# Attention epilogue: adding the two value halves before the transpose, stacking two finished units into one transpose, and the scratch tiles this moves

A Trainium2 kernel in Tile, reviewed for correctness before it was run.

## The reference

~~~python
import math
import jax, jax.numpy as jnp
from jax import lax
import numpy as np
D_MODEL = 1024
BATCH = 1
SEQ = 2048
DEPTH = 1
EPS = 1e-6
Q_BLOCK = 128
MLA_HEADS = 8
MLA_NOPE_DIM = 64
MLA_ROPE_DIM = 32
MLA_V_DIM = 64
Q_LORA_RANK = 256
KV_LORA_RANK = 128
ROPE_THETA = 10000.0
MLA_QK_DIM = MLA_NOPE_DIM + MLA_ROPE_DIM
SB_HEADS = 8
SB_HEAD_DIM = 64
MLA_WIDTH = MLA_HEADS * MLA_V_DIM
SB_WIDTH = SB_HEADS * SB_HEAD_DIM
MIX_WIDTH = MLA_WIDTH + SB_WIDTH
IN_SPLITS = (Q_LORA_RANK, KV_LORA_RANK, MLA_ROPE_DIM, SB_WIDTH, SB_WIDTH, SB_WIDTH)
IN_PROJ_WIDTH = sum(IN_SPLITS)
IN_SPLIT_POINTS = tuple(int(v) for v in np.cumsum(IN_SPLITS)[:-1])
D_FF = ((8 * D_MODEL + 3 * 256 - 1) // (3 * 256)) * 256
kernel_name = "hymba_mla_stickbreaking_swiglu"
def rmsnorm(x, g):
    xf = x.astype(jnp.float32)
    y = xf * lax.rsqrt(jnp.mean(xf * xf, axis=-1, keepdims=True) + EPS)
    return (y * g.astype(jnp.float32)).astype(x.dtype)
def rope_tables(positions, dim):
    inv_freq = ROPE_THETA ** (-jnp.arange(0, dim, 2, dtype=jnp.float32) / dim)
    ang = positions.astype(jnp.float32)[:, :, None] * inv_freq[None, None, :]
    return jnp.cos(ang)[:, None], jnp.sin(ang)[:, None]
def apply_rope(x, cos, sin):
    xf = x.astype(jnp.float32)
    x1, x2 = jnp.split(xf, 2, axis=-1)
    out = jnp.concatenate([x1 * cos - x2 * sin, x2 * cos + x1 * sin], axis=-1)
    return out.astype(x.dtype)
def to_query_blocks(q):
    b, h, s, d = q.shape
    return q.reshape(b, h, s // Q_BLOCK, Q_BLOCK, d).transpose(2, 0, 1, 3, 4)
def from_query_blocks(o):
    nb, b, h, qb, d = o.shape
    return o.transpose(1, 2, 0, 3, 4).reshape(b, h, nb * qb, d)
def mla_causal_attention(q, k, v):
    seq = q.shape[2]
    scale = 1.0 / math.sqrt(q.shape[-1])
    kf = k.astype(jnp.float32)
    vf = v.astype(jnp.float32)
    k_pos = jnp.arange(seq)
    nb = seq // Q_BLOCK
    def block(args):
        i, qb = args
        s = jnp.einsum("bhqd,bhkd->bhqk", qb.astype(jnp.float32), kf) * scale
        q_pos = i * Q_BLOCK + jnp.arange(Q_BLOCK)
        causal = k_pos[None, :] <= q_pos[:, None]
        p = jax.nn.softmax(jnp.where(causal, s, -jnp.inf), axis=-1)
        return jnp.einsum("bhqk,bhkd->bhqd", p, vf)
    o = lax.map(block, (jnp.arange(nb), to_query_blocks(q)))
    return from_query_blocks(o).astype(q.dtype)
def stick_breaking_attention(q, k, v):
    seq = q.shape[2]
    scale = 1.0 / math.sqrt(q.shape[-1])
    kf = k.astype(jnp.float32)
    vf = v.astype(jnp.float32)
    k_pos = jnp.arange(seq)
    nb = seq // Q_BLOCK
    def block(args):
        i, qb = args
        z = jnp.einsum("bhqd,bhkd->bhqk", qb.astype(jnp.float32), kf) * scale
        q_pos = i * Q_BLOCK + jnp.arange(Q_BLOCK)
        strict = k_pos[None, :] < q_pos[:, None]
        log_beta = jax.nn.log_sigmoid(z)
        log_one_minus = jnp.where(strict, jax.nn.log_sigmoid(-z), 0.0)
        suffix = lax.cumsum(log_one_minus, axis=3, reverse=True) - log_one_minus
        a = jnp.where(strict, jnp.exp(log_beta + suffix), 0.0)
        return jnp.einsum("bhqk,bhkd->bhqd", a, vf)
    o = lax.map(block, (jnp.arange(nb), to_query_blocks(q)))
    return from_query_blocks(o).astype(q.dtype)
def split_heads(t, n_heads):
    b, s, _ = t.shape
    return t.reshape(b, s, n_heads, -1).transpose(0, 2, 1, 3)
def merge_heads(t):
    b, h, s, d = t.shape
    return t.transpose(0, 2, 1, 3).reshape(b, s, h * d)
def setup_inputs(seed: int = 0) -> dict:
    key = jax.random.key(seed)
    ks = jax.random.split(key, 20)
    f32 = jnp.float32
    def w(k, shape, fan_in):
        return jax.random.normal(k, shape, f32) * (fan_in ** -0.5)
    def gain(k, shape):
        return 1.0 + 0.02 * jax.random.normal(k, shape, f32)
    x = jax.random.normal(ks[0], (BATCH, SEQ, D_MODEL), f32)
    positions = jnp.broadcast_to(jnp.arange(SEQ, dtype=jnp.int32), (BATCH, SEQ))
    return {
        "x": x,
        "positions": positions,
        "norm_mix": gain(ks[1], (DEPTH, D_MODEL)),
        "w_in": w(ks[2], (DEPTH, D_MODEL, IN_PROJ_WIDTH), D_MODEL),
        "q_latent_norm": gain(ks[3], (DEPTH, Q_LORA_RANK)),
        "w_uq": w(ks[4], (DEPTH, Q_LORA_RANK, MLA_HEADS * MLA_QK_DIM), Q_LORA_RANK),
        "kv_latent_norm": gain(ks[5], (DEPTH, KV_LORA_RANK)),
        "w_ukv": w(ks[6], (DEPTH, KV_LORA_RANK, MLA_HEADS * (MLA_NOPE_DIM + MLA_V_DIM)), KV_LORA_RANK),
        "out_norm_mla": gain(ks[7], (DEPTH, MLA_WIDTH)),
        "out_norm_sb": gain(ks[8], (DEPTH, SB_WIDTH)),
        "w_o": w(ks[9], (DEPTH, MIX_WIDTH, D_MODEL), MIX_WIDTH),
        "norm_ffn": gain(ks[10], (DEPTH, D_MODEL)),
        "w_gate": w(ks[11], (DEPTH, D_MODEL, D_FF), D_MODEL),
        "w_up": w(ks[12], (DEPTH, D_MODEL, D_FF), D_MODEL),
        "w_down": w(ks[13], (DEPTH, D_FF, D_MODEL), D_FF),
        "norm_final": gain(ks[14], (D_MODEL,)),
    }
def reference(x, positions, norm_mix, w_in, q_latent_norm, w_uq, kv_latent_norm,
              w_ukv, out_norm_mla, out_norm_sb, w_o, norm_ffn, w_gate, w_up,
              w_down, norm_final):
    b, s, _ = x.shape
    cos, sin = rope_tables(positions, MLA_ROPE_DIM)
    h = x
    for l in range(DEPTH):
        u = rmsnorm(h, norm_mix[l])
        proj = jnp.einsum("bsd,de->bse", u, w_in[l])
        c_q, c_kv, k_r, q_sb, k_sb, v_sb = jnp.split(proj, IN_SPLIT_POINTS, axis=-1)
        q = split_heads(jnp.einsum("bsr,re->bse", rmsnorm(c_q, q_latent_norm[l]), w_uq[l]), MLA_HEADS)
        q_nope, q_rope = q[..., :MLA_NOPE_DIM], q[..., MLA_NOPE_DIM:]
        q_rope = apply_rope(q_rope, cos, sin)
        kv = split_heads(jnp.einsum("bsr,re->bse", rmsnorm(c_kv, kv_latent_norm[l]), w_ukv[l]), MLA_HEADS)
        k_nope, v_mla = kv[..., :MLA_NOPE_DIM], kv[..., MLA_NOPE_DIM:]
        k_rope = apply_rope(k_r[:, None], cos, sin)
        q_mla = jnp.concatenate([q_nope, q_rope], axis=-1)
        k_mla = jnp.concatenate([k_nope, jnp.broadcast_to(k_rope, (b, MLA_HEADS, s, MLA_ROPE_DIM))], axis=-1)
        o_mla = merge_heads(mla_causal_attention(q_mla, k_mla, v_mla))
        o_sb = merge_heads(stick_breaking_attention(
            split_heads(q_sb, SB_HEADS), split_heads(k_sb, SB_HEADS), split_heads(v_sb, SB_HEADS)))
        merged = jnp.concatenate([rmsnorm(o_mla, out_norm_mla[l]), rmsnorm(o_sb, out_norm_sb[l])], axis=-1)
        h = h + jnp.einsum("bse,ed->bsd", merged, w_o[l])
        f = rmsnorm(h, norm_ffn[l])
        gate = jnp.einsum("bsd,df->bsf", f, w_gate[l])
        up = jnp.einsum("bsd,df->bsf", f, w_up[l])
        h = h + jnp.einsum("bsf,fd->bsd", jax.nn.silu(gate) * up, w_down[l])
    return rmsnorm(h, norm_final)
_drawn_inputs = setup_inputs
def setup_inputs(seed=0):
    import zlib
    import numpy as np
    out = dict(_drawn_inputs(seed))
    spreads = {}
    factors = {'q_latent_norm': 5.724,
     'out_norm_mla': 5.268,
     'out_norm_sb': 5.517,
     'norm_ffn': 5.206,
     'norm_final': 2.876}
    for name, (base, spread) in spreads.items():
        noise = np.random.default_rng([zlib.crc32(name.encode()), seed]).standard_normal(out[name].shape)
        drawn = base * np.exp(spread * noise) if base else spread * noise
        out[name] = __import__('jax').numpy.asarray(drawn.astype(out[name].dtype))
    for name, factor in factors.items():
        out[name] = (out[name] * factor).astype(out[name].dtype)
    return out
~~~

## The kernel before

This version passed the check below.

Parts that the change does not touch are left out, as marked.

~~~python
import heapq
import itertools
import math
import re
from contextlib import ExitStack
import concourse.bass as bass
import concourse.tile as tile
from concourse import mybir
from concourse._compat import with_exitstack
from concourse.masks import make_identity
F32 = mybir.dt.float32
F32R = mybir.dt.float32r
I32 = mybir.dt.int32
AF = mybir.ActivationFunctionType
ALU = mybir.AluOpType
AX = mybir.AxisListType
PSUM = bass.MemoryType.PSUM
DRAM = bass.MemoryType.DRAM
P = 128
T = 2048
D = 1024
NT = T // P
KC = D // P
TB = 512
NB = T // TB
BT = TB // P
H = 8
NOPE = 64
ROPE = 32
QR = 256
KVR = 128
VD = 64
QK = NOPE + ROPE
SBW = 512
W_LAT = QR + KVR + ROPE
FF = 2816
NF = FF // P
EPS = 1e-6
NEG = -float(2.0 ** 100)
MAGIC = 12582912.0
RANGE = 4096.0
# ... lines 42 to 44 left out
SW = 1024
S_B = 2
TP_B = 2
O_B = 1
KV_BUFS = 2
P_BUFS = 6
PH_BUFS = 2
W_BUFS = 5
RAW_BUFS = 3
AD_BUFS = 6
H_BUFS = 3
SG_BUFS = 4
NT_BUFS = 2
SWAP_SPAN = 0.5
AHEAD = 10
RT_BUFS = 3
SLACK = 0.0
PORT_WAIT = 100.0
DMA_ISSUE = 500.0
DMA_RATE = 300.0
DMA_DONE = 2000.0
NORM_LATE = 1
OS_ON = 'AA'
PENDING = 1
EARLY = 2
COPY_ON = 'VA'
A2_RANK = 1.0
A3_RANK = 2.0
F_RANKS = (2, 1.5, 2)
PROJECTS = ('L S0 S1 M Q0 S4 S5 K0 Q1 K1 S7 S6 Q2 K2 S2 Q3 K3 V0 R0 R1 V1 T0 R2 V2 T1 U0 R3 V3 T2 T3 V4 V6 U2 U3 V5 U1 V7 S3', 'S0 L S1 M S2 S3 Q0 S4 S5 Q1 K0 K1 Q2 S7 S6 K2 Q3 K3 R0 V0 R1 V1 T0 R2 V2 R3 V3 T3 U0 V4 T1 T2 U2 V7 U1 V5 U3 V6', 'S0 L S1 M Q0 S4 S5 K0 Q1 K1 S7 K3 S6 Q2 K2 R0 V0 Q3 R1 V1 T0 R2 T1 S2 S3 V2 R3 V3 T2 U0 V4 V5 T3 U1 V6 U2 V7 U3', 'L S0 S2 D D S1 M S3 S4 Q0 S5 K0 D Q1 K1 D K2 D D D Q2 S7 Q3 D K3 D R0 V0 R2 R1 V1 T0 V2 T1 R3 U0 T3 V3 V4 T2 V5 U1 U2 V6 U3 V7 D S6')
# ... lines 75 to 77 left out
H_AT = (5, 5, 8, 8)
# ... lines 79 to 83 left out
ORDER = (("P", 0), ("P", 1, {}, P1_RANK), ("A", 0, {}, A0_RANK), ("P", 2, {}, P2_RANK), ("A", 1, {}, A1_RANK), ("P", 3, {0: "D0"}, P3_RANK), ("A", 2, {}, A2_RANK), ("A", 3, {}, A3_RANK), ("F", 0, {D1_AT: "D1"}, F_RANKS[0]), ("F", 1, {D2_AT: "D2", D3_AT: "D3", H_AT: "H"}, F_RANKS[1]), ("F", (2, 3), {}, F_RANKS[2]))
ACC_FIRST = 3
ATT_FIRST = 0
DENSE_FIRST = 0
RANKS = (1, 0, 0, 2)
# ... lines 89 to 156 left out
class Plan:
    BANKS = 8
    ENGINES = ("tensor", "scalar", "vector", "gpsimd", "sync")
    HOP = {("tensor", "scalar"): 200.0, ("tensor", "vector"): 200.0, ("tensor", "tensor"): 0.0,
# ... lines 161 to 257 left out
    def order(self):
# ... lines 259 to 318 left out
        while len(result) < len(tasks) or events:
# ... lines 320 to 392 left out
            if not events:
                if len(result) < len(tasks):
                    raise RuntimeError("the plan is stuck")
                break
# ... lines 397 to 420 left out
    def issue(self, nc):
        def real(v):
# ... lines 423 to 425 left out
            if b.real is None:
                how = {} if not b.pool.managed else {"bufs": 1} if b.pool.psum else {"bufs": b.bufs}
                b.real = b.pool.pool.tile(b.shape, b.dtype, tag=f"bank{b.slot}" if b.pool.psum else b.tag, name=b.name,
# ... lines 429 to 435 left out
def layer(ctx, tc, x, positions, inv_freq, norm_mix, w_in, q_latent_norm, w_uq,
# ... lines 437 to 441 left out
    const = ctx.enter_context(tc.tile_pool(name="const", bufs=1))
    dram = ctx.enter_context(tc.tile_pool(name="dram", bufs=1, space=DRAM))
    diagonal = const.tile([P, 512], F32, name="diagonal")
    nc.vector.memset(diagonal[:, :512 - P], 0.0)
    ident = diagonal[:, 512 - P:]
    make_identity(nc, ident)
    identr = const.tile([P, P], F32R, name="identr")
    nc.vector.tensor_copy(identr, ident)
    mask = const.tile([P, P], F32R, name="mask")
    with tc.tile_pool(name="init", bufs=1) as init:
        maskf = init.tile([P, P], F32, name="maskf")
        nc.gpsimd.memset(maskf, 0.0)
        nc.gpsimd.affine_select(out=maskf, in_=maskf, compare_op=ALU.is_ge, fill=NEG, base=0,
                                pattern=[[-1, P]], channel_multiplier=1)
        nc.vector.tensor_copy(mask, maskf)
    halfpi = const.tile([P, 1], F32, name="halfpi")
    nc.vector.memset(halfpi, math.pi / 2)
    minus_half = const.tile([P, 2 * BT], F32, name="minus_half")
# ... lines 460 to 463 left out
    def scratch(shape, name, dt=F32):
        return store.tile(shape, dt, name=name)
# ... lines 466 to 474 left out
    def rstd_chain(pool, ss, n, dim, rs):
        v = pool.tile([P, n], F32, tag="rc_v", name="rc_v")
        plan.vector.tensor_scalar(v, ss, 1.0 / dim, EPS, op0=ALU.mult, op1=ALU.add)
        plan.gpsimd.tensor_tensor(out=rs, in0=v, in1=minus_half[:, :n], op=ALU.pow)
    def split_ps(ps, hi, lo, gain=None):
        if gain is None:
            plan.scalar.activation(hi, ps, AF.Copy)
            plan.vector.tensor_tensor(out=lo, in0=ps, in1=f32(hi), op=ALU.subtract)
        else:
# ... lines 484 to 486 left out
    def split_w(raw, hi, lo):
        plan.scalar.activation(hi, raw, AF.Copy)
        plan.vector.tensor_tensor(out=lo, in0=raw, in1=f32(hi), op=ALU.subtract)
    def mm3(ps, sh, sl, mh, ml, start, stop):
        plan.tensor.matmul(ps, lhsT=sh, rhs=mh, start=start, stop=False)
        plan.tensor.matmul(ps, lhsT=sh, rhs=ml, start=False, stop=False)
        plan.tensor.matmul(ps, lhsT=sl, rhs=mh, start=False, stop=stop)
    with ExitStack() as s:
        def planned(name, bufs):
            p = PlanPool(plan, s.enter_context(tc.tile_pool(name=name, bufs=bufs)), bufs)
            p.psum = False
            return p
        krp = planned("b_kr", 1)
        kv = planned("b_kv", KV_BUFS)
        qp = planned("b_q", 2)
        pp = planned("b_p", P_BUFS)
        wk = planned("b_wk", 2)
        st = planned("b_st", 3)
        psum = s.enter_context(tc.tile_pool(name="psum", bufs=1, space=PSUM))
        sp, tp, op, accp = [PlanPool(plan, psum, n) for n in (S_B, TP_B, O_B, None)]
        for p in (sp, tp, op, accp):
            p.psum = True
        SC_M = 1.0 / math.sqrt(QK)
        SC_S = 1.0 / math.sqrt(NOPE)
        kr = krp.tile([P, T], F32R, name="kr")
        rope_c = krp.tile([P, NT, ROPE // 2], F32, name="rope_c")
        rope_s = krp.tile([P, NT, ROPE // 2], F32, name="rope_s")
        def load_k(h, d_k, c0, w):
            k = kv.tile([P, SW], F32, tag="k", name="k")
# ... lines 516 to 518 left out
        def load_v(h, d_v, c0, w):
            v = kv.tile([P, SW // P, P], F32, tag="v", name="v")
            plan.sync.dma_start(v[:, :w // P, :], d_v[h, :, c0 // P:(c0 + w) // P, :])
            return v.bitcast(F32R)
        def load_q(h, b, d_q, g):
            res = []
            r0 = (h % 2) * 64
            for i in range(2):
                q = qp.tile([P, TB], F32, tag=f"q{i}", name=f"q{i}")
# ... lines 528 to 531 left out
        def scores(ps, k0, n, last, lhs):
            for i, (l, r, base) in enumerate(lhs):
                plan.tensor.matmul(ps[:, :n], lhsT=l, rhs=r[:, k0 - base:k0 - base + n], start=i == 0,
                                 stop=i == len(lhs) - 1 and not last)
            if last:
                plan.tensor.matmul(ps[:, n - P:n], lhsT=identr, rhs=mask, start=False, stop=True)
        def pieces(b, r, c0):
            nk = (b * BT + r + 1) * P
            end = min(nk, c0 + SW)
            return [(k0, min(512, end - k0), k0 + 512 >= nk) for k0 in range(c0, end, 512)]
        def mix(ot, r0, rows, v, c0, first=True, last=True):
            at = [{k0 // P + i: p[:, i * P:(i + 1) * P] for p, k0, n in row for i in range(n // P)} for row in rows]
            js = sorted(at[1])
            for ja in js[::2]:
                pair = [(j, [r for r in range(2) if j in at[r]]) for j in js if ja <= j < ja + 2]
                n = sum(len(rs) for _, rs in pair) * P
                pt = tp.tile([P, TB], F32, tag="tp", name="pt")
                x = 0
                for j, rs in pair:
                    for r in rs:
                        plan.tensor.transpose(pt[:, x:x + P], at[r][j], ident)
                        x += P
                ph = wk.tile([P, TB], F32R, tag="ph", name="ph", bufs=PH_BUFS)
                pl = wk.tile([P, TB], F32R, tag="pl", name="pl", bufs=PH_BUFS)
                split_ps(pt[:, :n], ph[:, :n], pl[:, :n])
                for half in (ph, pl):
                    x = 0
                    for j, rs in pair:
                        w = len(rs) * P
                        o0 = (r0 + rs[0]) * P
                        plan.tensor.matmul(ot[:, o0:o0 + w], lhsT=v[:, j - c0 // P, :], rhs=half[:, x:x + w],
                                           start=first and r0 == 0 and j == js[0] and half is ph,
                                           stop=last and r0 > 0 and j == js[-1] and half is pl)
                        x += w
        def mla_row(r, b, c0, k, q, mx, sm):
            rs_ = slice(r * P, (r + 1) * P)
            lhs = [(q[0][:, rs_], k, c0), (q[1][:, rs_], k, c0), (q[2][:, rs_], kr, 0)]
            m2 = wk.tile([P, 2], F32, tag="m2", name="m2", bufs=3)
            pss, res = [], []
            m = mx[:, r:r + 1]
            for i, (k0, n, last) in enumerate(pieces(b, r, c0)):
                ps = sp.tile([P, 512], F32, tag="s", name="ps_s")
                scores(ps, k0, n, last, lhs)
                plan.vector.reduce_max(out=m2[:, i:i + 1], in_=ps[:, :n], axis=AX.X)
                pss.append((ps, k0, n))
            if len(pss) == 2:
                plan.vector.tensor_scalar(m, m2[:, 0:1], m2[:, 1:2], -SC_M, op0=ALU.max, op1=ALU.mult)
            else:
                plan.vector.tensor_scalar(m, m2[:, 0:1], -SC_M, None, op0=ALU.mult)
            for i, (ps, k0, n) in enumerate(pss):
                p = pp.tile([P, 512], F32, tag="p", name="p")
# ... lines 583 to 585 left out
        def sb_row(r, b, c0, k, q, carry, carry_out):
# ... lines 587 to 590 left out
            tb = wk.tile([P, SW + 1], F32, tag="tb", name="tb", bufs=NT_BUFS)
            res = []
            for k0, n, last in reversed(parts):
                a = k0 - c0
                p = pp.tile([P, 512], F32, tag="p", name="p")
                ps = sp.tile([P, 512], F32, tag="s", name="ps_s")
# ... lines 597 to 608 left out
                else:
                    plan.vector.tensor_tensor_scan(tb[:, a:a + n][:, ::-1], rev, other, tb[:, a + n:a + n + 1],
                                                 op0=ALU.mult, op1=ALU.bypass)
                plan.gpsimd.tensor_tensor(out=p[:, :n], in0=p[:, :n], in1=tb[:, a + 1:a + n + 1], op=ALU.mult)
                res.append((p, k0, n))
            if carry_out is not None:
                plan.vector.tensor_copy(carry_out[:, r:r + 1], tb[:, 0:1])
            return res
        def wide(ap):
            return ap.unsqueeze(2).broadcast_to([P, BT, VD])
        class Unit:
            def __init__(self, g, h, b, prev):
# ... lines 621 to 625 left out
                if g == 0:
                    qr = qp.tile([P, TB], F32, tag="qr", name="qr")
                    plan.sync.dma_start(qr, d_qr[h, :, b * TB:(b + 1) * TB])
                    self.q.append(qr.bitcast(F32R))
            def rows(self, c0, k, v):
                self.c0, self.v, self.p = c0, v, []
                if self.g == 0:
                    self.mx = st.tile([P, BT], F32, tag="mx", name="mx")
                    self.sm = st.tile([P, 2, BT], F32, tag="sm", name="sm")
                    return [lambda r=r: mla_row(r, self.b, c0, k, self.q, self.mx, self.sm) for r in range(BT)]
                carry = self.prev.co if self.prev else None
                self.co = st.tile([P, BT], F32, tag="carry", name="carry") if c0 else None
                return [lambda r=r: sb_row(r, self.b, c0, k, self.q, carry, self.co) for r in range(BT)]
            def add(self, r, res):
                self.p.append(res)
                if r % 2:
                    more = self.g == 1 and self.prev is not None
                    if r == 1:
                        self.ot = self.prev.ot if more else op.tile([P, TB], F32, tag="ot", name="ot")
                    mix(self.ot, r - 1, self.p[-2:], self.v, self.c0, not more, not self.g or not self.c0)
                if r == BT - 1 and not (self.g and self.c0):
                    self.finish()
            def finish(self):
                os_ = wk.tile([P, TB], F32, tag="ph", name="os", bufs=PH_BUFS)
                if OS_ON[self.g] == "A":
                    plan.scalar.activation(os_, self.ot, AF.Copy)
                else:
                    plan.vector.tensor_copy(os_, self.ot)
                pt = tp.tile([P, BT, 2 * VD], F32, tag="tp", name="po")
                for r in range(BT):
                    plan.tensor.transpose(pt[:, r], os_[:, r * P:(r + 1) * P], ident)
                po = st.tile([P, BT, VD], F32, tag="po", name="po", bufs=3)
                plan.scalar.activation(po, pt[:, :, :VD], AF.Copy)
                plan.vector.tensor_tensor(out=po, in0=pt[:, :, VD:], in1=po, op=ALU.add)
                if not self.g:
                    if len(self.p[0]) == 2:
                        plan.vector.tensor_tensor(out=self.sm[:, 0], in0=self.sm[:, 0], in1=self.sm[:, 1], op=ALU.add)
                    self.sm = self.sm[:, 0]
                if self.c0:
                    self.o1 = po
                    return
                o = None if self.g else wk.tile([P, BT, VD], F32, tag="o", name="o")
                if self.g:
                    o = po
                else:
                    den = st.tile([P, BT], F32, tag="den", name="den")
                    if not self.prev:
                        plan.vector.reciprocal(den, self.sm)
                        plan.vector.tensor_tensor(out=o, in0=po, in1=wide(den), op=ALU.mult)
                    else:
                        o1, m1, s1 = self.prev.o1, self.prev.mx, self.prev.sm
                        top = st.tile([P, BT], F32, tag="top", name="top")
                        f = st.tile([P, 2, BT], F32, tag="f", name="f")
# ... lines 679 to 682 left out
                        plan.vector.tensor_tensor(out=den, in0=f[:, 0], in1=self.sm, op=ALU.mult)
                        plan.vector.tensor_tensor(out=top, in0=f[:, 1], in1=s1, op=ALU.mult)
                        plan.vector.tensor_tensor(out=den, in0=den, in1=top, op=ALU.add)
                        plan.vector.reciprocal(top, den)
                        for i in range(2):
                            plan.vector.tensor_tensor(out=f[:, i], in0=f[:, i], in1=top, op=ALU.mult)
                        plan.gpsimd.tensor_tensor(out=o1, in0=o1, in1=wide(f[:, 1]), op=ALU.mult)
                        plan.vector.tensor_tensor(out=o, in0=po, in1=wide(f[:, 0]), op=ALU.mult)
                        plan.vector.tensor_tensor(out=o, in0=o, in1=o1, op=ALU.add)
                c = self.g * 512 + self.h * VD
                plan.sync.dma_start(d_o[self.b][:, c:c + VD].rearrange("(t p) d -> p t d", p=P), o)
        pending = []
        def step(unit, c0, k, v):
            for r, row in enumerate(unit.rows(c0, k, v)):
                res = row()
                if len(pending) > PENDING:
                    pending.pop(0)()
                pending.append(lambda r=r, res=res: unit.add(r, res))
        def attention(b):
            for h in range(H):
# ... lines 703 to 711 left out
        def acc_tile(shape, dtype, name, pair=False):
            tile_ = accp.tile(shape, dtype, tag="acc", name=name)
# ... lines 714 to 725 left out
        hp = planned("c_h", H_BUFS)
        ew = planned("c_wk", 2)
        def transposed(src, gain, cs=range(KC), tags=t_tags):
            hs, ls = [], []
            n = len(src) * P
            for c in cs:
                ps = acc_tile([P, TB], F32, "ps_t")
                for t, x_t in enumerate(src):
                    k = c if x_t.shape[1] == D else c - cs[0]
                    plan.tensor.transpose(ps[:, t * P:(t + 1) * P], x_t[:, k * P:(k + 1) * P], ident)
                if len(tags) == KC:
                    pool, tag = tags[c]
                    both = pool.tile([P, 2, n], F32R, tag=tag, name="thl")
                    a, z = both[:, 0], both[:, 1]
                else:
                    a, z = [pool.tile([P, n], F32R, tag=tag, name=f"t{s}")
# ... lines 742 to 746 left out
        def weights(src, shape, parts=2):
            raw = wr.tile(shape, F32, tag="raw", name="raw")
            if isinstance(src, list):
                for i, part in enumerate(src):
                    plan.sync.dma_start(raw[:, i], part)
            else:
# ... lines 753 to 755 left out
            for i in range(parts):
                a = wp.tile([P, n] + shape[2:], F32R, tag="hi", name="whi")
                z = wp.tile([P, n] + shape[2:], F32R, tag="lo", name="wlo")
# ... lines 759 to 761 left out
        def squares(src, to):
            junk = cc.tile([P, 512], mybir.dt.bfloat16, tag="junk", name="junk")
            plan.scalar.activation(junk[:, :src.shape[-1]], src, AF.Square, accum_out=to)
        rfs = [small.tile([P, BT], F32, tag=f"rf{b}", name="rf", bufs=1) for b in range(NB)]
        def out_proj(b):
            steps = []
            for hf in range(2):
                res = {}
                def load(hf=hf, res=res):
                    ss = small.tile([P, 2, 2], F32, tag="sd", name="sd")
                    res["o"] = [[None, None], [None, None]]
                    for g in range(2):
                        for t in range(2):
                            r0 = (hf * 2 + t) * P
                            o = ad.tile([P, 512], F32, tag="ad", name="od")
# ... lines 777 to 779 left out
                    rs = small.tile([P, 2, 2], F32, tag="rd", name="rd")
# ... lines 781 to 785 left out
                def turn(g, hf=hf, res=res):
# ... lines 787 to 789 left out
                    if g == 0:
                        res["sf"] = small.tile([P, 2, 2], F32, tag="sf", name="sf")
                def project_out(q, hf=hf, res=res):
# ... lines 793 to 795 left out
                    for t in range(2):
                        x_t = ad.tile([P, 512], F32, tag="ad", name="hx")
# ... lines 798 to 819 left out
        def ffn_input(b, tags):
            res = ([], [])
            def half(g):
                hs = []
                for t in range(BT):
                    ht = ad.tile([P, 512], F32, tag="ad", name="ht")
# ... lines 826 to 828 left out
                for to, new in zip(res, transposed(hs, g_ffn, range(g * 4, g * 4 + 4), tags)):
                    to.extend(new)
            return res, [lambda: half(0), lambda: half(1)]
        def down(accs, order, hts, dws):
            for at in order:
                for dh in range(2):
                    ds_ = slice(dh * 512, (dh + 1) * 512)
                    for n in at:
                        ts_ = slice(n % BT * P, (n % BT + 1) * P)
                        ps = acc_tile([P, 512], F32, "ps_d")
# ... lines 839 to 844 left out
        def load_accs(blocks):
            accs = []
            for n, b in enumerate(blocks):
                for t in range(BT):
                    pool, tag = (apool, f"acc{t}") if n == 0 else (kv, "kv"[t % 2])
                    a = pool.tile([P, D], F32, tag=tag, name="acc")
# ... lines 851 to 853 left out
        def last_norm(blocks, accs, order):
            pool, tag = (kv, "v") if blocks == [1] else (wr, "raw")
            gfin = pool.tile([P, D], F32, tag=tag, name="gfin")
            plan.sync.dma_start(gfin, norm_final.unsqueeze(0).broadcast_to([P, D]))
            for n in order:
                a = accs[n]
                so = small.tile([P, 2], F32, tag="so", name="so")
# ... lines 861 to 863 left out
                ro = small.tile([P, 1], F32, tag="ro", name="ro")
# ... lines 865 to 868 left out
        def ffn(b, between):
            fh, fl = sources[b]
            def gate_up(c):
# ... lines 872 to 879 left out
                hh = hp.tile([P, TB], F32R, tag="hh", name="hh")
                hl = hp.tile([P, TB], F32R, tag="hl", name="hl")
                sg = ew.tile([P, TB], F32, tag="sg", name="sg", bufs=SG_BUFS)
                plan.scalar.activation(sg, pss[0], AF.Sigmoid)
                plan.vector.tensor_tensor(out=sg, in0=pss[0], in1=sg, op=ALU.mult)
                plan.vector.tensor_tensor(out=sg, in0=pss[1], in1=sg, op=ALU.mult)
                plan.scalar.activation(hh, sg, AF.Copy)
                plan.gpsimd.tensor_tensor(out=hl, in0=sg, in1=f32(hh), op=ALU.subtract)
                return [(hh, hl)]
            accs = []
# ... lines 890 to 899 left out
        SEVEN = {1: ((0, 0, 1, 1, 1), (0, 0, 1, 1, 1)), 2: ((1, 0, 1, 1, 1), (0, 0)), 3: ((0, 0), (0, 1, -1, 1, 1)),
                 4: ((1, 1), (1, 0, -1, 0, 0)), 5: ((0, 0, 1, 0, 1), (1, 1)), 6: ((1, 0, -1, 0, 0), (0, 0, 1, 0, 1)),
                 7: ((0, 1, -1, 1, 1), (1, 0, 1, 1, 1))}
        def place(pool, tag, n):
            bufs = {"rt": RT_BUFS, "ph": PH_BUFS, "pl": PH_BUFS}.get(tag)
            return pool.tile([P, n], F32R, tag=tag, name="fop", bufs=bufs)
        def fop_places():
            one = ([[(pp, "p")]] * P_BUFS + [[(qp, t)] for t in ("q0", "q1", "qr")] * 2 +
                   [[(wk, t)] for t in ("ph", "pl")] * PH_BUFS)
            for _ in range(NT_BUFS):
                two = wk.tile([P, 2, TB], F32R, tag="tb", name="fop", bufs=NT_BUFS)
                one += [two[:, 0], two[:, 1]]
            return one
        def pair_input(blocks):
            ops = {m: ([], []) for m in SEVEN}
            places = fop_places()
            kept = []
            def view(at):
                if isinstance(at, View):
                    return [(slice(0, TB), at)]
                n = TB // len(at)
                return [(slice(i * n, (i + 1) * n), place(pool, tag, n)) for i, (pool, tag) in enumerate(at)]
            def split(x, hi, lo):
                for sl, h in hi:
                    plan.scalar.activation(h, x[:, sl], AF.Copy)
                cuts = hi if len(hi) > len(lo) else lo
                for sl, _ in cuts:
                    h, l = [to[0][1][:, sl] if len(to) < len(cuts) else dict((str(a), v) for a, v in to)[str(sl)]
                            for to in (hi, lo)]
                    plan.vector.tensor_tensor(out=l, in0=x[:, sl], in1=f32(h), op=ALU.subtract)
            def chunk(j):
# ... lines 931 to 933 left out
                for n, b in enumerate(blocks):
                    for t2 in range(0, BT, 2):
                        ht = ad.tile([P, 2, 2, P], F32, tag="ad", name="ht")
# ... lines 937 to 942 left out
                if j % 2 == 0:
                    kept.append(kv.tile([P, 2, TB], F32, tag="k", name="x21"))
                v0, v1 = [kv.tile([P, 2, TB], F32, tag="v", name="xs") for _ in range(2)]
                x11, x12, x21, x22, s6 = v0[:, 0], v0[:, 1], kept[-1][:, j % 2], v1[:, 0], v1[:, 1]
                for g, n, x in ((0, 0, x11), (0, 1, x12), (1, 0, x21), (1, 1, x22)):
                    ps = acc_tile([P, TB], F32, "ps_t")
                    for t in range(BT):
                        plan.tensor.transpose(ps[:, t * P:(t + 1) * P], hts[n, t][:, g], ident)
                    plan.scalar.activation(x, ps, AF.Identity, scale=g_ffn[:, j + 4 * g:j + 4 * g + 1])
                for m, x, sums in ((2, x11, ()), (5, x22, ((s6, x11, x12, ALU.add),)), (6, s6, ()),
# ... lines 953 to 959 left out
            def rest():
                for j in range(4):
                    h1, l1, h7, l7 = [[(slice(0, TB), pool.tile([P, TB], F32R, tag=tag, name="fop"))]
                                      for pool, tag in t_tags[4 * j:4 * j + 4]]
                    (h11, l11), (h22, l22) = [[f32(ops[m][s][j][0][1]) for s in range(2)] for m in (2, 5)]
                    x11, x22 = [ad.tile([P, TB], F32, tag="ad", name="x") for _ in range(2)]
                    x21 = kept[j // 2][:, j % 2]
                    plan.gpsimd.tensor_tensor(out=x22, in0=h22, in1=l22, op=ALU.add)
                    plan.gpsimd.tensor_tensor(out=x11, in0=h11, in1=l11, op=ALU.add)
                    plan.gpsimd.tensor_tensor(out=x21, in0=x21, in1=x22, op=ALU.add)
                    plan.vector.tensor_tensor(out=x11, in0=x11, in1=x22, op=ALU.add)
                    for m, x, both in ((1, x11, (h1, l1)), (7, x21, (h7, l7))):
                        split(x, *both)
                        for to, v in zip(ops[m], both):
                            to.append(v)
            return ops, [lambda j=j: chunk(j) for j in range(4)], rest
        def extra_places():
            late = krp.tile([P, 4, TB], F32R, tag="kr", name="fops")
            frag = [(ew, "rt")] * RT_BUFS + [(st, "po")] * 3 + [(wk, "o")] * 2 + [(krp, "rope_c"), (krp, "rope_s")]
            frag = [frag[i:i + 2] for i in range(0, 10, 2)]
            ads, ds = [(ad, "ad")], [[t] for t in d_tags]
            return [late[:, 0], late[:, 1], late[:, 2], late[:, 3], ads] + frag + ds[:4] + ds[4:] + [ads, ads]
        def ffn_pair(blocks, ops, rest):
            def product(m, raws):
                of = [raws[i][:, :, r * P:(r + 1) * P] for r, i in zip(SEVEN[m][0][::3], SEVEN[m][0][1::3])]
                hi = wp.tile([P, 4, P], F32R, tag="hi", name="whi")
                lo = wp.tile([P, 4, P], F32R, tag="lo", name="wlo")
                if len(of) == 2:
                    to = of[0] if m in (6, 1, 7) else ad.tile([P, 4, P], F32, tag="ad", name="ws")
# ... lines 989 to 993 left out
                for k in range(4):
                    for i, (w, f) in enumerate(((hi, 0), (hi, 1), (lo, 0))):
                        for sl, v in ops[m][f][k]:
                            plan.tensor.matmul(ps[:, sl], lhsT=w[:, k], rhs=v, start=not k and not i,
                                               stop=k == 3 and i == 2)
                return ps
            def quarters(src, c):
                raws = [None, None]
                for i in (1, 0):
                    pool, tag = (kv, "v") if c == 0 and src is w_up and not i else (wr, "raw")
                    raws[i] = pool.tile([P, 4, 2 * P], F32, tag=tag, name="raw")
# ... lines 1005 to 1007 left out
                def tile_():
                    pool, tag, bufs = next(sum_next[src is w_up])
                    return pool.tile([P, TB], F32, tag=tag, name="sum", bufs=bufs)
                def add(to, x, ps, op=ALU.add):
                    plan.vector.tensor_tensor(out=to, in0=x, in1=ps, op=op)
                def one():
                    m4 = tile_()
                    plan.scalar.activation(m4, product(4, raws), AF.Copy)
                    m3 = tile_()
                    plan.scalar.activation(m3, product(3, raws), AF.Copy)
                    ps = product(5, raws)
                    c12 = tile_()
# ... lines 1020 to 1035 left out
            ALL = ((0, 1), (1, 0), (1, 1), (0, 0))
            def gate_up(c):
                gate, up = quarters(w_gate, c), quarters(w_up, c)
                res = [[None, None], [None, None]]
                def gated(q):
                    sg = ad.tile([P, TB], F32, tag="ad", name="sg")
                    plan.scalar.activation(sg, gate[0][q], AF.Sigmoid)
                    plan.vector.tensor_tensor(out=gate[0][q], in0=gate[0][q], in1=sg, op=ALU.mult)
                def hidden(q):
                    pool, tag = next(hi_next)
                    hh = pool.tile([P, TB], F32R, tag=tag, name="hh")
                    h = up[0][q]
                    plan.vector.tensor_tensor(out=h, in0=h, in1=gate[0][q], op=ALU.mult)
                    plan.scalar.activation(hh, h, AF.Copy)
                    hl = ew.tile([P, TB], F32R, tag="sg", name="hl", bufs=SG_BUFS)
                    plan.gpsimd.tensor_tensor(out=hl, in0=h, in1=f32(hh), op=ALU.subtract)
                    res[q[0]][q[1]] = (hh, hl)
                steps = [(part, which) for which in (gate, up) for part in range(4)]
                if c == 0:
                    steps = [(0, gate), (1, gate), (0, up), (1, up), (2, gate), (2, up), (3, gate), (3, up)]
                done = set()
                for at, (part, which) in enumerate(steps):
                    if c == 0 and at == 0:
                        rest()
                    which[1][part]()
                    done.add((part, which is up))
                    for u, f in enumerate((gated, hidden)):
                        for need, qs in (({0}, ALL[:2]), ({1, 2}, ALL[2:3]), ({3}, ALL[3:])):
                            if part in need and (which is up) == bool(u) and all((p, bool(u)) in done for p in need):
# ... lines 1065 to 1067 left out
            hi_next = itertools.cycle([(hp, "hl")] * 3 + [(ad, "ad")])
            sum_next = [itertools.cycle([(ew, "sg", SG_BUFS)]), itertools.cycle([(hp, "hh", H_BUFS)])]
            accs, order = [], [*range(BT, 2 * BT), *range(BT)]
            for c in range(0, NF, 2):
# ... lines 1072 to 1076 left out
        def rope_tables():
            n2 = ROPE // 2
            tmp = wr.tile([P, 2 * NT + 3, n2], F32, tag="raw", name="rope_tmp")
            a, k = tmp[:, 0:NT, :], tmp[:, NT:2 * NT, :]
            frq, ps = tmp[:, 2 * NT, :], tmp[:, 2 * NT + 1, :]
            pi = wr.tile([NT, P], I32, tag="raw", name="pi")
            plan.sync.dma_start(pi, positions[0].rearrange("(t p) -> t p", p=P))
            pf = wr.tile([NT, P], F32, tag="raw", name="pf")
            plan.vector.tensor_copy(pf, pi)
            plan.sync.dma_start(frq, inv_freq.unsqueeze(0).broadcast_to([P, n2]))
            pt = acc_tile([P, NT], F32, "pt")
            plan.tensor.transpose(pt, pf, ident[:NT, :NT])
            plan.vector.tensor_copy(ps, pt)
            plan.vector.tensor_tensor(out=a, in0=ps.unsqueeze(2).broadcast_to([P, NT, n2]),
                                    in1=frq.unsqueeze(1).broadcast_to([P, NT, n2]), op=ALU.mult)
            for unit in (RANGE, 1.0):
                plan.vector.tensor_scalar(k, a, 1.0 / (2.0 * math.pi * unit), None, op0=ALU.mult)
                plan.vector.tensor_scalar(k, k, MAGIC, None, op0=ALU.add)
                plan.vector.tensor_scalar(k, k, -MAGIC, None, op0=ALU.add)
                for c in (C1, C2, C3):
                    plan.vector.scalar_tensor_tensor(out=a, in0=k, scalar=-c * unit, in1=a,
                                                   op0=ALU.mult, op1=ALU.add)
            near_pi = 3.1415925
            plan.vector.tensor_scalar(a, a, near_pi, -near_pi, op0=ALU.min, op1=ALU.max)
            plan.scalar.activation(rope_s, a, AF.Sin)
            plan.vector.scalar_tensor_tensor(out=k, in0=a, scalar=-1.0, in1=a, op0=ALU.mult, op1=ALU.max)
            plan.scalar.activation(rope_c, k, AF.Sin, bias=halfpi, scale=-1.0)
        def strip(c0, n):
            return [w for hf in range(2) for w in
# ... lines 1106 to 1108 left out
        def rotate(ps3, nh, g, packs):
            n2 = ROPE // 2
            cs = rope_c[:, g, :].unsqueeze(1).broadcast_to([P, nh, n2])
            sn = rope_s[:, g, :].unsqueeze(1).broadcast_to([P, nh, n2])
            ps4 = ps3.rearrange("p h (s e) -> p h s e", e=n2)
            r = ew.tile([P, nh, ROPE], F32, tag="rt", name="rot", bufs=RT_BUFS)
            r2 = ew.tile([P, nh, ROPE], F32, tag="rt", name="rotb", bufs=RT_BUFS)
# ... lines 1116 to 1123 left out
            for h0 in range(0, nh, 4):
                n = min(4, nh)
                pk = ad.tile([P, n, 4, ROPE], F32R, tag="ad", name="pk")
                for i in hi_at:
                    plan.scalar.activation(pk[:, :, i, :], r[:, h0:h0 + n], AF.Copy)
                for i in lo_at:
                    plan.vector.tensor_tensor(out=pk[:, :, i, :], in0=r[:, h0:h0 + n], in1=f32(pk[:, :, hi_at[0], :]),
# ... lines 1131 to 1133 left out
        def project(b, between=()):
            between = list(between)
            out_tags = itertools.cycle([(ew, "sg", SG_BUFS)] + [(pp, "p", P_BUFS)] * (b == 0))
            tok = slice(b * TB, (b + 1) * TB)
            def store_v(ps3, g, h0, dst):
                n = ps3.shape[1]
                for i in range(0, n, 4):
                    vt = ad.tile([P, 4, 2, VD], F32R, tag="ad", name="vt")
# ... lines 1142 to 1144 left out
            def store_pair(ps, dst, j):
                a, z = [pool.tile([P, TB], F32R, tag=tag, name=name, bufs=bufs) for name, (pool, tag, bufs) in
# ... lines 1147 to 1151 left out
            ss = small.tile([P, 2, BT], F32, tag="ss", name="ss")
            for t in range(BT):
                xt = apool.tile([P, D], F32, tag=f"acc{t}", name="xt")
# ... lines 1155 to 1158 left out
            rs = small.tile([P, BT], F32, tag="rs", name="rs")
# ... lines 1160 to 1175 left out
            lats = [apool.tile([P, W_LAT], F32, tag=f"acc{t}", name="lat") for t in range(BT)]
            sl = small.tile([P, 2, BT], F32, tag="sl", name="sl")
            for t2 in range(0, BT, 2):
# ... lines 1179 to 1187 left out
                for i in range(2):
                    t = t2 + i
                    if COPY_ON[0] == "A":
                        plan.scalar.activation(lats[t], pss[i][:, :W_LAT], AF.Copy)
                    else:
                        plan.vector.tensor_copy(lats[t], pss[i][:, :W_LAT])
# ... lines 1194 to 1196 left out
            def scale_latents():
                rl = small.tile([P, 2, BT], F32, tag="rl", name="rl")
# ... lines 1199 to 1204 left out
            def turn_latents():
                ps_kr = acc_tile([P, TB], F32R, "ps_kr")
                for t in range(BT):
                    plan.tensor.transpose(ps_kr[:, t * P:(t + 1) * P], pks[t].rearrange("p h i e -> p (h i e)"), identr)
                plan.scalar.activation(kr[:, tok], f32(ps_kr), AF.Copy)
                for c in range(3):
                    ps = acc_tile([P, TB], F32, "ps_t")
                    for t in range(BT):
                        plan.tensor.transpose(ps[:, t * P:(t + 1) * P], lats[t][:, c * P:(c + 1) * P], ident)
                    a = hp.tile([P, TB], F32R, tag="hh", name="lh")
                    z = hp.tile([P, TB], F32R, tag="hl", name="ll")
# ... lines 1216 to 1225 left out
            heads = w_uq[0].rearrange("(c p) (h e) -> p c h e", p=P, e=QK)
            kvh = w_ukv[0].rearrange("p (h e) -> p h e", e=NOPE + VD)
            def mla_q(j, ws):
                wh, wl = ws
# ... lines 1230 to 1240 left out
            def mla_v(t, ws):
# ... lines 1242 to 1244 left out
                mm3(ps, lh[2][:, ts_], ll[2][:, ts_], wh, wl, True, True)
                store_v(ps.rearrange("p (h d) -> p h d", d=VD), b * BT + t, 0, d_mv)
            def mla_qr(t, ws):
                wh, wl = ws
# ... lines 1249 to 1255 left out
            def turn_qr(t, pks):
                for hf in range(2):
                    pq = acc_tile([P, 4, P], F32R, "ps_pq")
                    for i in range(4):
                        plan.tensor.transpose(pq[:, i, :], pks[hf][:, i].rearrange("p i e -> p (i e)"), identr)
                    qt = ew.tile([P, 4, P], F32R, tag="sg", name="qt", bufs=SG_BUFS)
                    plan.scalar.activation(qt, f32(pq), AF.Copy)
                    plan.sync.dma_start(d_qr[hf * 4:hf * 4 + 4, :, b * TB + t * P:b * TB + (t + 1) * P].rearrange("h p n -> p h n"),
                                        f32(qt))
# ... lines 1265 to 1307 left out
        gains = krp.tile([P, 3 * KC + 3], F32, name="gains")
        g_mix, g_ffn, g_out = [gains[:, i * KC:(i + 1) * KC] for i in range(3)]
        g_ql, g_kvl = gains[:, 3 * KC:3 * KC + 2], gains[:, 3 * KC + 2:]
        def load_gains():
            rows = ad.tile([3 * KC + 3, P], F32, tag="ad", name="gain_rows")
# ... lines 1313 to 1346 left out
_INS = ["x", "positions", "inv_freq", "norm_mix", "w_in", "q_latent_norm", "w_uq", "kv_latent_norm",
        "w_ukv", "out_norm_mla", "out_norm_sb", "w_o", "norm_ffn", "w_gate", "w_up", "w_down", "norm_final"]
def kernel(**inputs):
# ... lines 1350 to 1356 left out
    for name in _INS:
        a = np.ascontiguousarray(inputs[name])
        arrays[f"in_{name}"] = a
        args.append(nc.dram_tensor(f"in_{name}", a.shape, mybir.dt.from_np(a.dtype), kind="ExternalInput").ap())
    o = nc.dram_tensor("out", (1, T, D), F32, kind="ExternalOutput").ap()
# ... lines 1362 to 1366 left out
~~~

## The change

The accumulator `ot` holds the high-part product in partitions 0–63 and the low-part product in 64–127. The new epilogue adds the two halves before transposing, so one finished unit fills only 64 partitions, and two successive units share one stacked tile `os` and one set of four transposes. Each unit then finishes in `complete`, reading its half of the transposed tile straight from PSUM. The three `po` buffers in `st` are replaced by one `os` and one `po` tile in `krp`, and the scratch list of the paired FFN is rewritten to match.

~~~diff
--- before.py
+++ after.py
@@ -645,29 +645,34 @@
                     mix(self.ot, r - 1, self.p[-2:], self.v, self.c0, not more, not self.g or not self.c0)
                 if r == BT - 1 and not (self.g and self.c0):
                     self.finish()
             def finish(self):
-                os_ = wk.tile([P, TB], F32, tag="ph", name="os", bufs=PH_BUFS)
-                if OS_ON[self.g] == "A":
-                    plan.scalar.activation(os_, self.ot, AF.Copy)
-                else:
-                    plan.vector.tensor_copy(os_, self.ot)
-                pt = tp.tile([P, BT, 2 * VD], F32, tag="tp", name="po")
-                for r in range(BT):
-                    plan.tensor.transpose(pt[:, r], os_[:, r * P:(r + 1) * P], ident)
-                po = st.tile([P, BT, VD], F32, tag="po", name="po", bufs=3)
-                plan.scalar.activation(po, pt[:, :, :VD], AF.Copy)
-                plan.vector.tensor_tensor(out=po, in0=pt[:, :, VD:], in1=po, op=ALU.add)
                 if not self.g:
                     if len(self.p[0]) == 2:
                         plan.vector.tensor_tensor(out=self.sm[:, 0], in0=self.sm[:, 0], in1=self.sm[:, 1], op=ALU.add)
                     self.sm = self.sm[:, 0]
+                if not stacked:
+                    stacked.append(krp.tile([P, TB], F32, tag="os", name="os"))
+                os_, at = stacked[0], (len(stacked) - 1) * VD
+                half = wk.tile([P, TB], F32, tag="ph", name="oh", bufs=PH_BUFS)
+                plan.scalar.activation(half[:VD], self.ot[VD:], AF.Copy)
+                plan.vector.tensor_tensor(out=os_[at:at + VD], in0=self.ot[:VD], in1=half[:VD], op=ALU.add)
+                stacked.append(self)
+                if len(stacked) < 3:
+                    return
+                pt = tp.tile([P, BT, 2 * VD], F32, tag="tp", name="po")
+                for r in range(BT):
+                    plan.tensor.transpose(pt[:, r], os_[:, r * P:(r + 1) * P], ident)
+                for i, unit in enumerate(stacked[1:]):
+                    unit.complete(pt[:, :, i * VD:(i + 1) * VD])
+                stacked.clear()
+            def complete(self, po):
                 if self.c0:
                     self.o1 = po
                     return
-                o = None if self.g else wk.tile([P, BT, VD], F32, tag="o", name="o")
+                o = wk.tile([P, BT, VD], F32, tag="o", name="o")
                 if self.g:
-                    o = po
+                    plan.scalar.activation(o, po, AF.Copy)
                 else:
                     den = st.tile([P, BT], F32, tag="den", name="den")
                     if not self.prev:
                         plan.vector.reciprocal(den, self.sm)
@@ -685,13 +690,15 @@
                         plan.vector.tensor_tensor(out=den, in0=den, in1=top, op=ALU.add)
                         plan.vector.reciprocal(top, den)
                         for i in range(2):
                             plan.vector.tensor_tensor(out=f[:, i], in0=f[:, i], in1=top, op=ALU.mult)
-                        plan.gpsimd.tensor_tensor(out=o1, in0=o1, in1=wide(f[:, 1]), op=ALU.mult)
+                        p1 = krp.tile([P, BT, VD], F32, tag="po", name="po")
+                        plan.vector.tensor_tensor(out=p1, in0=o1, in1=wide(f[:, 1]), op=ALU.mult)
                         plan.vector.tensor_tensor(out=o, in0=po, in1=wide(f[:, 0]), op=ALU.mult)
-                        plan.vector.tensor_tensor(out=o, in0=o, in1=o1, op=ALU.add)
+                        plan.vector.tensor_tensor(out=o, in0=o, in1=p1, op=ALU.add)
                 c = self.g * 512 + self.h * VD
                 plan.sync.dma_start(d_o[self.b][:, c:c + VD].rearrange("(t p) d -> p t d", p=P), o)
+        stacked = []
         pending = []
         def step(unit, c0, k, v):
             for r, row in enumerate(unit.rows(c0, k, v)):
                 res = row()
@@ -974,10 +981,10 @@
                             to.append(v)
             return ops, [lambda j=j: chunk(j) for j in range(4)], rest
         def extra_places():
             late = krp.tile([P, 4, TB], F32R, tag="kr", name="fops")
-            frag = [(ew, "rt")] * RT_BUFS + [(st, "po")] * 3 + [(wk, "o")] * 2 + [(krp, "rope_c"), (krp, "rope_s")]
-            frag = [frag[i:i + 2] for i in range(0, 10, 2)]
+            frag = [(ew, "rt")] * RT_BUFS + [(krp, "po")] + [(wk, "o")] * 2 + [(krp, "rope_c"), (krp, "rope_s")]
+            frag = [frag[i:i + 2] for i in range(0, 8, 2)] + [[(krp, "os")]]
             ads, ds = [(ad, "ad")], [[t] for t in d_tags]
             return [late[:, 0], late[:, 1], late[:, 2], late[:, 3], ads] + frag + ds[:4] + ds[4:] + [ads, ads]
         def ffn_pair(blocks, ops, rest):
             def product(m, raws):
~~~

## The check

The check is the build for the chip, then a run in the instruction-level simulator with its race detector on. The run must end, and the outputs must be finite and agree with the reference within bounds. The ways it can end:

A. it passes
B. a data race: two accesses to the same memory (SBUF, PSUM or DRAM) that nothing orders, a PSUM bank conflict among them
C. a semaphore race: a wait that different increments can meet, or an increment or clear that is not ordered with a wait and can change what the wait sees
D. deadlock or hang: instructions wait on each other for ever, whether the build finds the cycle, the simulator stops, or the run times out
E. NaN or inf turns up in an output or on the way
F. wrong values: finite, but they differ from the reference by more than the check allows
G. a read of memory that was never written or still holds another tile's data, or an access out of bounds
H. the build refuses the kernel: no space, an operand or instruction that the hardware rules do not allow, or a check of the builder such as low-precision accumulation
I. the chip stops the program with an error

## The review, before the run

**Stacking.** `stacked` holds the tile and then the units. `at = (len(stacked) - 1) * VD` gives 0 for the first unit and 64 for the second, and at length 3 the pair is transposed and the list cleared. Both halves of `os_` are written before any transpose reads it. Transposed columns 0–63 belong to unit 0 and 64–127 to unit 1, which matches `pt[:, :, i * VD:(i + 1) * VD]`.

**Parity.** `finish` runs for every MLA strip and only for the last stick-breaking strip. Blocks 0 and 1 have 8 × 2 = 16 finishes, and blocks 2 and 3 have 8 × 3 = 24. Both are even, so no unit is left waiting and no pair crosses a block. `out_proj` therefore still finds every write to `d_o` traced earlier.

**Operand rules.** `plan.scalar.activation(half[:VD], self.ot[VD:], AF.Copy)` moves partitions 64–127 to 0–63, on a quadrant boundary. The add then takes one PSUM input and one SBUF input, both starting at partition 0. The old `plan.gpsimd` product on `o1` would now touch PSUM, which GPSIMD cannot do. It has become a vector product into `p1`, and the following add has two SBUF inputs. Each vector instruction has at most one PSUM operand.

**PSUM lifetime, the least trusted place.** `self.o1 = po` is now a view of a `tp` bank, not an SBUF copy, and `TP_B = 2`. The unit order in `attention` is not shown. Taking MLA strips first, six finishes pair as (h0 m1, h0 m0), (h0 sb, h1 m1), (h1 m0, h1 sb). The second pair's bank stays live until the third pair completes.

In between, `mix` has one `tp` slot, and its `pt` is freed by `split_ps` regardless of the held bank. The third pair's `pt` takes that slot, `complete` reads both banks, and both go free. With stick-breaking first, again only one bank is held at a time. A jam needs two held views, which means block 3 overtaking block 2; the single `ot` bank (`O_B = 1`) makes that unlikely.

**Other slots.** `mx` and `sm` have 3 buffers. Worst case is h1 m1, h1 m0 and h2 m1 live together, since `PENDING = 1` runs the last `add` after row 1 of the next unit. That is exactly three. `half` takes the `ph` slot that the old `os_` took, for a shorter time. `os` has one buffer, and its next first write waits only for four transposes. `p1` dies within `complete`.

**Bank conflict.** ScalarE may copy a stick-breaking half of `pt` while VectorE scales the MLA half of the same bank. No data dependency orders these reads. Tile serialises same-bank accesses of two engines within one tensor, so the collision described in the Trainium skill's "PSUM — Partial Sum Buffer" is avoided. The two reads of `ot` are ordered through `half`.

**Space.** Removed: `st` `po`, 3 × 1 KiB per partition. Added: `os` at 2 KiB and `po` at 1 KiB. The net is zero.

**`extra_places`.** The list was five pairs and is now four pairs plus the single `[(krp, "os")]`, still five entries. `rest` takes only `ops[m][s][j][0][1]` for m in (2, 5), so split entries must not reach those operands. Positions 0–3 stay split and position 4 becomes whole, so no new split entry appears. `split` copes with mixed lengths through `cuts`, and `place` falls back to `krp`'s single buffer.

**Numerics.** The same two fp32 terms are added, before rather than after an fp32 pass-through transpose. The sums of `sm` still precede every use.

**Not visible.** `View.__getitem__` is asked for a bare slice, as in `self.ot[VD:]`, and the plan's slot policy is left out. Both are small risks to the build.

A 79%, B 4%, C 1%, D 7%, E 1%, F 3%, G 2%, H 3%, I 0%

Forecast: A

## The result

The version passed the check.

## An earlier try

An earlier version of this change was refused by the build:

~~~text
AssertionError: In a pool, same tags must have the same bufs, align_bytes and offset, but bufs 3 != 1 or align_bytes 32 != 32 or offset None != None for po
  line 1370, in kernel: layer(tc, *args, o)
  line 1353, in layer: plan.issue(nc)
  line 432, in issue: args = [real(a) for a in t.args]
  line 428, in real: b.real = b.pool.pool.tile(b.shape, b.dtype, tag=f"bank{b.slot}" if b.pool.psum else b.tag, name=b.name,
~~~

From that version to this one:

~~~diff
--- before.py
+++ after.py
@@ -645,19 +645,19 @@
                     mix(self.ot, r - 1, self.p[-2:], self.v, self.c0, not more, not self.g or not self.c0)
                 if r == BT - 1 and not (self.g and self.c0):
                     self.finish()
             def finish(self):
                 if not self.g:
                     if len(self.p[0]) == 2:
                         plan.vector.tensor_tensor(out=self.sm[:, 0], in0=self.sm[:, 0], in1=self.sm[:, 1], op=ALU.add)
                     self.sm = self.sm[:, 0]
                 if not stacked:
-                    stacked.append(st.tile([P, TB], F32, tag="os", name="os", bufs=1))
+                    stacked.append(krp.tile([P, TB], F32, tag="os", name="os"))
                 os_, at = stacked[0], (len(stacked) - 1) * VD
                 half = wk.tile([P, TB], F32, tag="ph", name="oh", bufs=PH_BUFS)
                 plan.scalar.activation(half[:VD], self.ot[VD:], AF.Copy)
                 plan.vector.tensor_tensor(out=os_[at:at + VD], in0=self.ot[:VD], in1=half[:VD], op=ALU.add)
                 stacked.append(self)
                 if len(stacked) < 3:
                     return
                 pt = tp.tile([P, BT, 2 * VD], F32, tag="tp", name="po")
                 for r in range(BT):
@@ -685,19 +685,19 @@
                         plan.vector.tensor_tensor(out=f[:, 0], in0=self.mx, in1=top, op=ALU.subtract)
                         plan.vector.tensor_tensor(out=f[:, 1], in0=m1, in1=top, op=ALU.subtract)
                         plan.scalar.activation(f, f, AF.Exp, scale=-1.0)
                         plan.vector.tensor_tensor(out=den, in0=f[:, 0], in1=self.sm, op=ALU.mult)
                         plan.vector.tensor_tensor(out=top, in0=f[:, 1], in1=s1, op=ALU.mult)
                         plan.vector.tensor_tensor(out=den, in0=den, in1=top, op=ALU.add)
                         plan.vector.reciprocal(top, den)
                         for i in range(2):
                             plan.vector.tensor_tensor(out=f[:, i], in0=f[:, i], in1=top, op=ALU.mult)
-                        p1 = st.tile([P, BT, VD], F32, tag="po", name="po", bufs=1)
+                        p1 = krp.tile([P, BT, VD], F32, tag="po", name="po")
                         plan.vector.tensor_tensor(out=p1, in0=o1, in1=wide(f[:, 1]), op=ALU.mult)
                         plan.vector.tensor_tensor(out=o, in0=po, in1=wide(f[:, 0]), op=ALU.mult)
                         plan.vector.tensor_tensor(out=o, in0=o, in1=p1, op=ALU.add)
                 c = self.g * 512 + self.h * VD
                 plan.sync.dma_start(d_o[self.b][:, c:c + VD].rearrange("(t p) d -> p t d", p=P), o)
         stacked = []
         pending = []
         def step(unit, c0, k, v):
             for r, row in enumerate(unit.rows(c0, k, v)):
@@ -976,20 +976,20 @@
                     plan.gpsimd.tensor_tensor(out=x21, in0=x21, in1=x22, op=ALU.add)
                     plan.vector.tensor_tensor(out=x11, in0=x11, in1=x22, op=ALU.add)
                     for m, x, both in ((1, x11, (h1, l1)), (7, x21, (h7, l7))):
                         split(x, *both)
                         for to, v in zip(ops[m], both):
                             to.append(v)
             return ops, [lambda j=j: chunk(j) for j in range(4)], rest
         def extra_places():
             late = krp.tile([P, 4, TB], F32R, tag="kr", name="fops")
-            frag = [(ew, "rt")] * RT_BUFS + [(st, "po")] + [(wk, "o")] * 2 + [(krp, "rope_c"), (krp, "rope_s")]
-            frag = [frag[i:i + 2] for i in range(0, 8, 2)] + [[(st, "os")]]
+            frag = [(ew, "rt")] * RT_BUFS + [(krp, "po")] + [(wk, "o")] * 2 + [(krp, "rope_c"), (krp, "rope_s")]
+            frag = [frag[i:i + 2] for i in range(0, 8, 2)] + [[(krp, "os")]]
             ads, ds = [(ad, "ad")], [[t] for t in d_tags]
             return [late[:, 0], late[:, 1], late[:, 2], late[:, 3], ads] + frag + ds[:4] + ds[4:] + [ads, ads]
         def ffn_pair(blocks, ops, rest):
             def product(m, raws):
                 of = [raws[i][:, :, r * P:(r + 1) * P] for r, i in zip(SEVEN[m][0][::3], SEVEN[m][0][1::3])]
                 hi = wp.tile([P, 4, P], F32R, tag="hi", name="whi")
                 lo = wp.tile([P, 4, P], F32R, tag="lo", name="wlo")
                 if len(of) == 2:
                     to = of[0] if m in (6, 1, 7) else ad.tile([P, 4, P], F32, tag="ad", name="ws")
~~~

## Which parts matter

Each of these was run through the same check:

- the change without its part at lines 649 to 659 (from `os_ = wk.tile([P, TB], F32, tag="ph", name="os", bufs=PH_BUFS)`) of the kernel before: was refused by the build ("ValueError: Not enough space for pool "c_wk" with 11 kb per partition, max_allocated=0 in MemoryType.SB. There was 8.1875 kb per partition left /   Pool allocated at kernel.py:496 /   line 1381, in kernel: layer(tc, *args, o)")
- the change without its part at lines 667 to 669 (from `o = None if self.g else wk.tile([P, BT, VD], F32, tag="o", name="o")`) of the kernel before: was refused by the build ("AssertionError: assertion failed: matches!(in_space, MemoryType::SB | MemoryType::DRAM) /   line 1370, in kernel: layer(tc, *args, o) /   line 1353, in layer: plan.issue(nc)")

## Why

**The `po` tag.** The earlier try decides this. It wrote `p1 = st.tile([P, BT, VD], F32, tag="po", name="po", bufs=1)`, and the build refused it with `bufs 3 != 1 ... for po`.

The FFN scratch list claims the same tag through `place`. Its table `{"rt": RT_BUFS, "ph": PH_BUFS, "pl": PH_BUFS}.get(tag)` has no entry for `po`, so it passes `bufs=None`. The 3 is then evidently the pool's own count, from `st = planned("b_st", 3)`. The old `bufs=3` matched it. `krp = planned("b_kr", 1)` defaults to 1, so the attention request and the scratch request now agree. `os` was moved with it; whether `os` would have been refused next was not run.

**SBUF space.** The removed `po` tiles held 4 × 64 × 4 bytes = 1 KiB each, 3 KiB in all. The added `os` takes 512 × 4 = 2 KiB and `po` takes 1 KiB, so the net is zero.

Leaving out the removal at lines 649 to 659 brings the old three `po` buffers back beside the new tiles. `c_wk` then needs 11 KiB and finds 8.1875. If those 3 KiB are the only difference, 11.1875 KiB is left for it now, a margin of 0.1875 KiB. The removal is therefore needed for the build.

**The PSUM view must not reach a DMA.** `complete` receives `pt[:, :, i * VD:(i + 1) * VD]`, which lies in PSUM. The stick-breaking branch used to say `o = po`, and `o` goes straight into `plan.sync.dma_start`. With lines 667 to 669 kept as before, the build stops on `matches!(in_space, MemoryType::SB | MemoryType::DRAM)`. `plan.scalar.activation(o, po, AF.Copy)` makes the copy that is needed.

The same move made the old `plan.gpsimd` product on `o1` impossible, since GpSimd cannot access PSUM. It is now a vector product into `p1`. The version with the gpsimd line kept was not run. `p1` also keeps the last add's operands in SBUF.

**Stacking.** `at` is 0, then 64. The two adds write disjoint halves of `os_`, and the transposes are traced after both. The visible guards suggest 16 or 24 finishes per block, both even, so no unit stays in `stacked` at a block's end. An odd count would leave a unit uncompleted or pair it across blocks (not run). The `self.sm` sum stays in `finish`, ahead of the early return, so each unit has its sum before `complete` uses it.

**Scratch widths.** `extra_places` keeps five fragments: four pairs of 1 KiB tiles, each holding 256 columns, and one 2 KiB tile holding 512. Each request fits the tile it reuses.

**What stays open.** `self.o1 = po` may hold one of the two `tp` banks (`TP_B = 2`) until a later pair completes. The pass shows that this schedule did not stick. No run varied the unit order, `TP_B` or the buffers of `mx` and `sm`, so the slack there is unmeasured. The numerical margin and any change in speed are not shown either.

## On a chip

The Trainium skill's "PSUM — Partial Sum Buffer" says that ScalarE and VectorE reading one bank and quadrant at once is a hardware error. `complete` may have both engines read one `pt`, so a chip run rests on the generated ordering between them, which only the simulator has exercised here. The new half-add has one SBUF input and one PSUM input, so it lacks the two SBUF inputs in different quadrants needed to start the hang described in "VectorE: DVE Perf Modes".

## The review in hindsight

The forecast was right. The steps that carried it were the operand check on `o1`, the byte count ("The net is zero"), and the remark that `place` "falls back to `krp`'s single buffer". The earlier try failed on that last point: the same tag in `st` with `bufs=1` met a pool default of 3.

There is one real gap. Under operand rules the review followed the PSUM view into the gpsimd product but never into `plan.sync.dma_start`. The ScalarE copy that replaces `o = po` appears in the review only as a party to a possible bank conflict, not as something the DMA needs, although the run without it was refused by the build. A sentence following `po` to every consumer would have closed it.

The `tp` bank reasoning is consistent with the pass. It depends on a unit order that lies in left-out lines, and no run tests it more closely.

## What to carry to other kernels

When a change lets a PSUM view live on in place of an SBUF copy, follow it to every consumer: a DMA cannot read PSUM and neither can GpSimd. When a tag's buffer count or pool changes, find every other request for that tag, including helpers that pass no count and take the pool's default. Count the bytes freed against the bytes added, since here the run that left the old 3 KiB in place was refused for lack of space.
